# A change to a kernel

A Trainium2 kernel in raw Bass. Each change is traced through the code before it is run; then its result is given, and at the end why.

## The inputs

From the reference program:

~~~python
D_MODEL = 1024
BATCH = 1
SEQ = 512
DEPTH = 2
N_MIXERS = 2
N_SSD_LAYERS = (DEPTH + N_MIXERS - 1) // N_MIXERS
N_LRU_LAYERS = DEPTH // N_MIXERS
SSD_EXPAND = 2
SSD_D_INNER = SSD_EXPAND * D_MODEL
SSD_HEADDIM = 64
SSD_HEADS = SSD_D_INNER // SSD_HEADDIM
SSD_GROUPS = 4
SSD_HPG = SSD_HEADS // SSD_GROUPS
SSD_D_STATE = 128
SSD_CONV = 4
SSD_CHUNK = 128
SSD_CONV_DIM = SSD_D_INNER + 2 * SSD_GROUPS * SSD_D_STATE
SSD_IN_DIM = SSD_D_INNER + SSD_CONV_DIM + SSD_HEADS
LRU_WIDTH = 1280
LRU_HEADS = 10
LRU_BLOCK = LRU_WIDTH // LRU_HEADS
LRU_CONV = 4
LRU_C = 8.0
D_FF = 4 * D_MODEL
FFN_CONV = 3
EPS = 1e-6
N_EVEN = (DEPTH + 1) // 2
N_ODD = DEPTH // 2
HGRN_DIM = D_MODEL // 2
HGRN_HEAD_DIM = 128
HGRN_HEADS = HGRN_DIM // HGRN_HEAD_DIM
HGRN_CHUNK = 64
S5_DIM = D_MODEL - HGRN_DIM
S5_GROUP = 16
S5_GROUPS = S5_DIM // S5_GROUP
S5_STATE = 64
S5_DT_MIN = 1e-3
S5_DT_MAX = 1e-1
EVEN_IN = 4 * HGRN_DIM + S5_DIM
MLA_HEADS = 8
MLA_Q_RANK = 384
MLA_KV_RANK = 256
def setup_inputs(seed=0):
    out = dict(first_inputs(seed))
    for name, value in second_inputs(seed + 1).items():
        if name != "x":
            out[name + "_2"] = value
    return out
def setup_inputs(seed=0):
    import zlib
    import numpy as np
    out = dict(_drawn_inputs(seed))
    spreads = {}
    factors = {'ssd_conv_b': 3.292,
     'lru_b_gx': 8.0,
     'lru_b_ga': 8.0,
     'lru_b_out': 3.267,
     'ffn_conv_b': 3.815,
     'norm_mix_g_2': 6.161,
     'norm_ffn_g_2': 5.36,
     'final_norm_g_2': 8.309,
     'hgrn_lb_logits_2': 3.295,
     'hgrn_norm_g_2': 8.0,
     's5_a_re_2': 64.0,
     's5_a_im_2': 64.0,
     's5_log_dt_2': 64.0,
     's5_b_re_2': 64.0,
     's5_b_im_2': 64.0,
     's5_c_re_2': 64.0,
     's5_c_im_2': 64.0,
     's5_b_glu_2': 46.584,
     'mla_q_norm_g_2': 8.0,
     'mla_kv_norm_g_2': 8.0,
     'ffn_conv_b_2': 7.817}
    for name, (base, spread) in spreads.items():
        noise = np.random.default_rng([zlib.crc32(name.encode()), seed]).standard_normal(out[name].shape)
        drawn = base * np.exp(spread * noise) if base else spread * noise
        out[name] = __import__('jax').numpy.asarray(drawn.astype(out[name].dtype))
    for name, factor in factors.items():
        out[name] = (out[name] * factor).astype(out[name].dtype)
    return out
~~~

## The kernel

This version passes the check below. Parts that the changes do not touch are left out, as marked.

~~~python
import math
from contextlib import ExitStack
import numpy as np
import concourse.bass as bass
from concourse import mybir
from concourse.alu_op_type import AluOpType as ALU
ACT = mybir.ActivationFunctionType
F32 = mybir.dt.float32
F32R = mybir.dt.float32r
I32 = mybir.dt.int32
AX = mybir.AxisListType
P = 128
T = 512
D = 1024
KD = D // P
NC = T // P
# ... lines 17 to 25 left out
HG = 4
# ... lines 27 to 30 left out
RING = 5
# ... lines 32 to 35 left out
COLUMNS = [
# ... lines 37 to 40 left out
    ("lb", 8), ("hgrn_g", 4), ("s5_are", 16), ("s5_aim", 16), ("s5_logdt", 16), ("s5_d", 4), ("b_glu", 4),
# ... lines 42 to 49 left out
LRU_ORDER = [("lru_a", 5, 1024), ("lru_g0", 1, 512), ("lru_b", 2, 1024), ("lru_g1", 1, 512), ("lru_c", 2, 1024),
             ("lru_g2", 1, 512), ("lru_d", 1, 1024), ("lru_g3", 1, 512), ("lru_e", 2, 1024), ("lru_g4", 1, 512),
             ("lru_f", 8, 1024)]
# ... lines 53 to 58 stand in the diff
    *LRU_ORDER, ("lru_out", 16, 640),
    ("f1_up0", 32, 1024), ("f1_dn0", 16, 1024), ("f1_up1", 32, 1024), ("f1_dn1", 16, 1024),
    ("ev_in", 20, 1024), ("glu", 2, 1024), ("ev_out", 8, 1024),
# ... lines 62 to 65 left out
UNIT0, WIDTH, _n = {}, [], 0
for _name, _k, _w in SEGMENTS:
    UNIT0[_name] = _n
    WIDTH += [_w] * _k
    _n += _k
UNITS = _n
TILES = [
# ... lines 73 to 76 left out
    ("ev_in", 20, 1, 1), ("glu", 4, 1, 2), ("ev_out", 8, 1, 1),
    ("f2_up0", 24, 1, 1), ("f2_dn0", 8, 2, 1), ("f2_up1", 20, 1, 1), ("f2_dn1", 8, 2, 1),
    ("od_in", 7, 1, 1), ("uqr", 4, 1, 2), ("uqn", 8, 1, 2), ("uk", 8, 1, 4), ("uv", 8, 1, 4), ("od_out", 8, 1, 1),
    ("f3_up0", 24, 1, 1), ("f3_dn0", 8, 2, 1), ("f3_up1", 20, 1, 1), ("f3_dn1", 8, 2, 1),
]
WIDE = {"ev_in", "od_in", *(f"f{f}_up{a}" for f in range(4) for a in range(2))}
# ... lines 83 to 88 stand in the diff
    PART0[_name] = _n
    for _t in range(_k):
        _banks = BANKS.get(_name, range(4))
# ... lines 92 to 112 left out
    def link(self, ins):
        self(ins)
        self.sync()
        return self.n
def build_program(nc, dram, out_dram):
    ctx = ExitStack()
    with ctx:
        KB = 1024
# ... lines 121 to 130 left out
        BIG, M_, H_ = place["big"], place["m"], place["h"]
        def at(name, offset, shape, dt=F32):
            return nc.alloc_sbuf_tensor_at(name, list(shape), dt, offset=offset)
# ... lines 134 to 146 left out
        raw = at("raw", place["raw"], [P, RING, 1024])
# ... lines 148 to 155 left out
        ipre = at("ipre", place["ipre"], [P, T])
# ... lines 157 to 180 left out
        bn = at("bn", M_, [P, NC, P])
        ent = at("ent", M_ + 2 * KB, [P, 3, 512])
        xdd = at("xdd", M_ + 8 * KB, [P, 2, 512])
        xb_hi = at("xb_hi", M_, [P, 3, T], F32R)
        xb_lo = at("xb_lo", M_ + 6 * KB, [P, 3, T], F32R)
# ... lines 186 to 194 left out
        ev = at("ev", BIG, [P, 20, T])
        lbv = at("lbv", M_ + 15 * KB, [P, 6, 4])
        seg64 = at("seg64", M_ + 12 * KB, [P, T])
# ... lines 198 to 209 stand in the diff
        tab = at("tab", M_, [P, 2, S5T, S5L])
        ttmp = at("ttmp", BIG + 72 * KB, [P, 2, S5T, 32])
        braw = at("braw", M_ + 8 * KB, [P, 2, S5T, 16])
        pb = [at("pb0", place["nacc"], [P, 2, S5T, 16]), at("pb1", place["ipre"], [P, 2, S5T, 16])]
# ... lines 214 to 218 left out
        cw = [[at("cw00", BIG + 72 * KB, [P, 8, 5, 32]), at("cw01", BIG + 77 * KB, [P, 8, 5, 32])],
              [at("cw10", BIG + 82 * KB, [P, 8, 5, 32]), at("cw11", H_ + 8 * KB, [P, 8, 5, 32])]]
        zt = at("zt", H_ + 13 * KB, [P, P])
        wb = at("wb", BIG + 16 * KB, [P, 2, S5T, P])
        magt = at("magt", H_ + 24 * KB, [P, 4, 2, 4, S5L])
# ... lines 224 to 263 left out
        bank = [ctx.enter_context(nc.psum_tensor(f"bank{b}", [P, T], F32)) for b in range(8)]
        def sem(name):
            return ctx.enter_context(nc.semaphore(name))
        w_in = [sem(f"w_in{s}") for s in range(RING)]
# ... lines 268 to 275 left out
        n_sq, n_mm, n_rms, n_inv, n_t, n_hi, n_lo = (sem("n_" + s) for s in ("sq", "mm", "rms", "inv", "t", "hi", "lo"))
        s_sq, s_acc, s_mm, s_rms, s_inv = (sem("s_" + s) for s in ("sq", "acc", "mm", "rms", "inv"))
        p_hi, p_lo, b_t, x_new = (sem("p_" + s) for s in ("high", "low", "t", "x"))
        def w(eng, s, v):
            wait(eng, s, v)
        def split_hi(u):
# ... lines 282 to 288 left out
            act.activation(whi[:, s, 0:WIDTH[u]], raw[:, s, 0:WIDTH[u]], ACT.Copy).then_inc(hi_done, 1)
        class Stage:
# ... lines 291 to 293 left out
            def bank(self, t):
                return bank[PLACE[self.name, t][0]]
            def free(self, t):
                return bank_free[PLACE[self.name, t][0]]
            def split_ahead(self, k):
                split_hi(self.u0 + k + RING)
            def unit_ready(self, eng, k):
                w(eng, done, UNIT_END[self.u0 + k])
            def tile_ready(self, eng, t):
                w(eng, done, self.part0 + (t + 1) * self.q)
# ... lines 304 to 306 left out
            def freed(self, eng, t):
                b, n = PLACE[self.name, t]
                w(eng, bank_free[b], n + 1)
            def all_freed(self, eng, banks):
                for b in banks:
                    w(eng, bank_free[b], USED[self.name][b])
            def pe_tile(self, pe, t, rhs, ready=None):
                self.pe_start(pe, t)
                out = self.bank(t)[:]
                kt = 0
                n = sum(self.ks)
                for q, blocks in enumerate(self.ks):
                    u = self.u0 + t * self.q + q
                    s = u % RING
                    w(pe, split_done, u + 1)
                    for b in range(blocks):
                        if ready is not None:
                            ready(kt)
                        hi, lo = rhs(kt)
                        wh, wl = whi[:, s, b * P:b * P + P], wlo[:, s, b * P:b * P + P]
                        pe.matmul(out, wh, hi, start=kt == 0, stop=False)
                        pe.matmul(out, wh, lo, start=False, stop=False)
                        last = pe.matmul(out, wl, hi, start=False, stop=kt == n - 1)
                        kt += 1
                    last.then_inc(done, 1)
# ... lines 332 to 364 left out
        stage = {name: Stage(name, KS.get(name, (8,)), q, p) for name, _, q, p in TILES}
        def col(name, k=0, n=1):
            c = COL[name] + k
            if isinstance(c, int):
                return cols[:, c:c + n]
            return cols[:, bass.ds(c, n)]
        class Norm:
            count = dict(sq=0, mm=0, rms=0, t=0, hi=0)
            def __init__(self, K, src, gain, n, mode, hi=None, lo=None, squared=None):
                c = Norm.count
                self.squared = squared or src
                self.K, self.src, self.gain, self.n, self.mode = K, src, gain, n, mode
                self.hi, self.lo = hi, lo
                self.sq0, self.m0, self.r0, self.t0, self.h0 = c["sq"], c["mm"], c["rms"], c["t"], c["hi"]
                c["sq"] += K
                c["mm"] += K
                c["rms"] += 1
                c["t"] += K
                if mode == "split":
                    c["hi"] += K
            def square(self, act, ready, n):
                act.wait_ge(ready, n)
                w(act, n_mm, self.m0 - 1)
                act.activation(sqb[:, self.sq0 % 2, :], self.squared(0), ACT.Square).then_inc(n_sq, 1)
            def root(self, act):
                act.wait_ge(n_mm, self.m0 + 1)
                w(act, n_inv, self.r0)
                act.activation(rms[:], bank[7][:], ACT.Ln, bias=eps[:], scale=1.0 / self.n).then_inc(n_rms, 1)
                act.wait_ge(n_rms, self.r0 + 1)
                w(act, n_t, self.t0)
                act.activation(inv[:], rms[:], ACT.Exp, scale=-0.5).then_inc(n_inv, 1)
            def high(self, act):
                act.wait_ge(n_t, self.t0 + 1)
                act.activation(self.hi(0), ntmp[:, self.t0 % 2, :], ACT.Copy).then_inc(n_hi, 1)
            def pe(self, pe):
                for k in range(self.K):
                    w(pe, n_sq, self.sq0 + k + 1)
                    pe.matmul(bank[7][:], ones[:], sqb[:, (self.sq0 + k) % 2, :], start=k == 0,
                              stop=k == self.K - 1).then_inc(n_mm, 1)
            def scaled(self, dve, ready, n):
                dve.wait_ge(ready, n)
                dve.wait_ge(n_inv, self.r0 + 1)
                w(dve, n_lo, self.h0 - 1)
                dve.scalar_tensor_tensor(out=ntmp[:, self.t0 % 2, :], in0=self.src(0), scalar=self.gain(0), in1=inv[:],
                                         op0=ALU.mult, op1=ALU.mult).then_inc(n_t, 1)
            def low(self, dve):
                dve.wait_ge(n_hi, self.h0 + 1)
                dve.tensor_tensor(self.lo(0), ntmp[:, self.t0 % 2, :], self.hi(0).bitcast(F32), ALU.subtract).then_inc(n_lo, 1)
            def lo_ready(self, pe, k):
                w(pe, n_lo, self.h0 + k + 1)
# ... lines 415 to 424 left out
        class Stat:
# ... lines 426 to 429 left out
            def square(self, act, k, src):
                if k == 0:
                    w(act, s_acc, 6 * self.i)
                elif k == 1:
                    w(act, s_mm, self.i)
                else:
                    w(act, s_acc, 6 * self.i + max(k - 2, 1))
                act.activation(sqb[:, k % 2, :], src, ACT.Square).then_inc(s_sq, 1)
            def root(self, act, dst):
                act.wait_ge(s_mm, self.i + 1)
                w(act, s_inv, self.i)
                act.activation(rms[:], bank[7][:], ACT.Ln, bias=eps[:], scale=1.0 / D).then_inc(s_rms, 1)
                act.wait_ge(s_rms, self.i + 1)
                act.activation(dst, rms[:], ACT.Exp, scale=-0.5).then_inc(s_inv, 1)
# ... lines 444 to 451 left out
            def pe(self, pe):
                pe.wait_ge(s_acc, 6 * self.i + 6)
                w(pe, s_rms, self.i)
                pe.matmul(bank[7][:], ones[:], nacc[:], start=True, stop=False)
                pe.wait_ge(s_sq, 8 * self.i + 8)
                pe.matmul(bank[7][:], ones[:], sqb[:, 1, :], start=False, stop=True).then_inc(s_mm, 1)
# ... lines 458 to 476 left out
        class Pre:
# ... lines 478 to 484 left out
            def act_high(self, act, k):
                act.activation(h_hi[:, k, :], self.x(k), ACT.Copy, scale=self.gain(k)).then_inc(p_hi, 1)
# ... lines 487 to 529 left out
        class FFN:
# ... lines 531 to 543 left out
            def pe(self, pe):
                for a in range(2):
                    up, dn = self.up[a], self.dn[a]
                    if a == 0:
                        self.norm.pe_first(pe, [(up, t) for t in range(3)])
                    for t in range(3 if a == 0 else 0, 2 * self.pairs[a]):
                        up.pe_tile(pe, t, rhs_h)
                    for t in range(KD):
                        dn.pe_tile(pe, t, lambda kt: (act_hi[:, kt, :], act_lo[:, kt, :]),
                                   (lambda kt: up.freed(pe, 2 * kt + 1)) if t == 0 else None)
            def act(self, act, down=None):
                func = ACT.Gelu_apprx_tanh if self.kind == "gelu" else ACT.Silu
                for a in range(2):
                    up, dn, prev = self.up[a], self.dn[a], self.prev[a]
                    for j in range(self.pairs[a]):
# ... lines 559 to 562 left out
                        act.activation(bg[:], tg[:, e, :], ACT.Identity, bias=self.prm_col(j + prev, 3),
                                       scale=self.prm_col(j + prev, 2)).then_inc(self.tap, 1)
                        up.split_ahead(2 * j)
                        act.wait_ge(self.cv, n + 1)
                        act.activation(tg[:, e, :], bg[:], func).then_inc(up.free(2 * j), 1)
                        if self.taps == 2:
                            act.wait_ge(self.u, i * 2 + 2)
                            act.activation(bv[:], tv[:, e, :], ACT.Identity, bias=self.prm_col(j + prev, 7),
                                           scale=self.prm_col(j + prev, 6)).then_inc(self.tap, 1)
# ... lines 572 to 579 left out
            def dve(self, dve, after=None):
                for a in range(2):
                    up, dn, prev = self.up[a], self.dn[a], self.prev[a]
                    def low(j):
                        dve.wait_ge(self.hi, self.p0 + j + prev + 1)
                        dve.tensor_tensor(act_lo[:, j, :], up.bank(2 * j + 1)[:], act_hi[:, j, :].bitcast(F32),
                                          ALU.subtract).then_inc(up.free(2 * j + 1), 1)
# ... lines 587 to 598 left out
                    for j in range(self.pairs[a]):
# ... lines 600 to 602 left out
                        dve.tensor_tensor(tg[:, e, :], bg[:], ipre[:], ALU.mult).then_inc(self.u, 1)
# ... lines 604 to 618 left out
                    for t in range(KD):
                        dn.tile_ready(dve, t)
                        dst = (xT if onto_x else mT)[:, t, :]
                        if onto_x or a == 1:
                            dve.tensor_tensor(dst, dn.bank(t)[:], dst, ALU.add).then_inc(dn.free(t), 1)
                        else:
                            dve.tensor_copy(dst, dn.bank(t)[:]).then_inc(dn.free(t), 1)
# ... lines 626 to 655 left out
        def residual_pre_dve(dve, st, pre):
            for t in range(KD):
                st.tile_ready(dve, t)
                dve.tensor_tensor(xT[:, t, :], xT[:, t, :], st.bank(t)[:], ALU.add).then_inc(st.free(t), 1)
# ... lines 660 to 670 left out
        Norm.count = dict(sq=NX, mm=SSD_G, rms=SSD_G, t=NX, hi=NX)
# ... lines 672 to 676 left out
        def chunk(t3, c):
            return t3[:, c * P:(c + 1) * P]
# ... lines 679 to 854 left out
        def ssd_act(act, own):
# ... lines 856 to 896 left out
            for t in range(24):
                dt_step(t)
                act.wait_ge(s_u, t + 1)
                act.activation(st.bank(t)[:], ctap[:, t % 2, :], ACT.Identity, bias=col("ssd_conv", t * 5 + 4),
                               scale=col("ssd_conv", t * 5 + 3)).then_inc(s_tap, 1)
# ... lines 902 to 908 left out
            def exps(i):
                for e in range(2):
                    h = 2 * i + e
                    act.wait_ge(p_cs, h + 1)
                    act.activation(bank[4 + e][:], bank[4 + e][:], ACT.Exp).then_inc(p_E, 1)
                act.wait_ge(p_c2, i + 1)
                w(act, p_om, i)
                act.activation(ec[:], bank[6][:], ACT.Exp).then_inc(p_ec, 1)
            def z_tanh_of(i):
                act.wait_ge(z_scaled, i + 1)
                w(act, z_gate, i)
                act.activation(zr[:], zt.bank(i)[:], ACT.Tanh, scale=0.5).then_inc(z_tanh, 1)
                zt.split_ahead(i)
            def square(j):
                g, k = j // 4, j % 4
                act.wait_ge(p_g, j + 1)
                if k < 2:
                    w(act, gn_mm, g)
                else:
                    act.wait_ge(gn_acc, 2 * g + k - 1)
                act.activation(sqg[:] if k else nacc[:], xbc[:, j, :], ACT.Square).then_inc(gn_sq, 1)
            def inverse(g):
                act.wait_ge(gn_mm, g + 1)
                act.activation(bank[6][:], bank[6][:], ACT.Ln, bias=eps[:], scale=1.0 / 512).then_inc(gn_ln, 1)
                act.wait_ge(gn_ln, g + 1)
                act.wait_ge(g_ent, 3 * min(g + 2, SSD_G))
                act.activation(bank[7][:], bank[6][:], ACT.Exp, scale=-0.5).then_inc(gn_inv, 1)
# ... lines 936 to 958 left out
        def ssd_dve(dve, own):
# ... lines 960 to 963 left out
            dve.tensor_tensor(x, st.bank(0)[:], ipre[:], ALU.mult).then_inc(st.free(0), 1)
# ... lines 965 to 1019 left out
            for t in range(24):
# ... lines 1021 to 1031 left out
                dve.tensor_tensor(ctap[:, t % 2, :], b[:], ipre[:], ALU.mult).then_inc(s_u, 1)
# ... lines 1033 to 1051 left out
            def z_scale(i):
                b = zt.bank(i)[:]
                zt.tile_ready(dve, i)
                dve.tensor_tensor(b, b, ipre[:], ALU.mult).then_inc(z_scaled, 1)
# ... lines 1056 to 1059 left out
            def gated(i):
                dve.wait_ge(z_gate, i + 1)
                dve.wait_ge(p_ev, i + 1)
                dve.scalar_tensor_tensor(out=xbc[:, i, :], in0=xbc[:, i, :], scalar=0.5, in1=zt.bank(i)[:], op0=ALU.mult,
                                         op1=ALU.mult).then_inc(zt.free(i), 1)
# ... lines 1065 to 1107 left out
            for t in range(KD):
                so.tile_ready(dve, t)
                dve.tensor_copy(mT[:, t, :], so.bank(t)[:]).then_inc(so.free(t), 1)
# ... lines 1111 to 1156 left out
        def lru_act(act, own):
# ... lines 1158 to 1162 left out
            def tanhs(g):
                st = l_gate[g]
                for t in range(4):
                    h, b = 2 * g + t // 2, st.bank(t)[:]
                    st.tile_ready(act, t)
                    if t % 2 == 0:
                        act.activation(b, b, ACT.Tanh, bias=col("lru_bgx", h), scale=0.5).then_inc(l_sg, 1)
                    else:
                        act.activation(ga[:, h, :], b, ACT.Tanh, bias=col("lru_bga", h), scale=0.5).then_inc(st.free(t), 1)
# ... lines 1172 to 1175 left out
            def decay(k):
                l_gate[k // 2].freed(act, 2 * (k % 2) + 1)
                own.link(act.activation(lth[:, k, :], ga[:, k, :], ACT.Tanh, bias=lam8[:, 1, k:k + 1],
                                        scale=lam8[:, 1, k:k + 1]))
                act.activation(ga[:, k, :], ga[:, k, :], ACT.Exp, bias=lam8[:, 0, k:k + 1],
                               scale=lam8[:, 0, k:k + 1]).then_inc(l_a, 1)
            def root(k):
                act.wait_ge(l_q, k + 1)
                act.activation(lth[:, k, :], lth[:, k, :], ACT.Sqrt, scale=0.25).then_inc(l_s, 1)
            def gelu(k):
                act.wait_ge(l_u, NL + k + 1)
                act.activation(ybr[:, k, :], ybr[:, k, :], ACT.Gelu_apprx_tanh, bias=col("lru_by", k)).then_inc(l_y, 1)
# ... lines 1188 to 1191 left out
            for j in range(NL):
# ... lines 1193 to 1200 left out
                act.activation(st.bank(t)[:], ltap[:, j % 2, 3:T + 3], ACT.Identity, bias=col("lru_conv", 5 * j + 4),
                               scale=col("lru_conv", 5 * j + 3)).then_inc(l_tap, 1)
# ... lines 1203 to 1248 left out
        def lru_dve(dve, own):
            own.link(dve.memset(ltap[:, :, 0:3], 0.0))
            norm1.stat.inverse_ready(dve)
            def scale_x(j):
# ... lines 1253 to 1255 left out
                dve.tensor_tensor(b, b, ipre[:], ALU.mult).then_inc(l_u, 1)
            def scale_y(k):
                st, t = l_in[NL + k]
                st.tile_ready(dve, t)
                dve.tensor_tensor(ybr[:, k, :], st.bank(t)[:], ipre[:], ALU.mult).then_inc(st.free(t), 1)
                st.freed(dve, t)
                dve.engine_nop().then_inc(l_u, 1)
            def conv(j):
# ... lines 1264 to 1266 left out
                for n in (1, 2, 3):
# ... lines 1268 to 1271 left out
                    else:
                        ins.then_inc(st.free(t), 1)
                st.freed(dve, t)
                dve.engine_nop().then_inc(l_x, 1)
            def gated(g):
                st = l_gate[g]
                for e in range(2):
# ... lines 1279 to 1281 left out
                    dve.scalar_tensor_tensor(out=xbr[:, k, :], in0=st.bank(2 * e)[:], scalar=1.0, in1=xbr[:, k, :],
                                             op0=ALU.add, op1=ALU.mult).then_inc(st.free(2 * e), 1)
# ... lines 1284 to 1349 left out
            for t in range(KD):
                so.tile_ready(dve, t)
                dve.tensor_scalar(mT[:, t, :], so.bank(t)[:], col("lru_bout", t), None, ALU.add).then_inc(so.free(t), 1)
        e_u, e_lb, e_f, e_ln, e_b, e_eb, e_q, e_enb, e_kd, e_d, e_k2e, e_k2 = (
            sem("e_" + s) for s in ("scaled", "lb", "f", "ln", "b", "eb", "q", "enb", "kd", "d", "k2e", "k2"))
        e_tr, e_vn, e_at, e_am, e_ds, e_st, e_o, e_og = (sem("e_" + s) for s in ("tr", "vn", "at", "am", "ds", "st", "o", "og"))
        v_in, v_prm, v_exp, v_bb, v_ca, v_tr, v_wb, v_k0p, v_cp = (
            sem("v_" + s) for s in ("in", "prm", "exp", "bb", "ca", "tr", "wb", "k0p", "cp"))
        v_bu, v_mm, v_v, v_w, v_om, v_s, v_y = (sem("v_" + s) for s in ("bu", "mm", "v", "w", "om", "s", "y"))
        v_ex, v_wd, v_u = (sem("v_" + s) for s in ("ex", "wd", "u"))
# ... lines 1360 to 1366 stand in the diff
        ffn2 = FFN(2, (12, 10), "silu", "ffn2_0", ffn_pre2)
        norm3 = pre("mix_g2", 1)
# ... lines 1369 to 1377 stand in the diff
                w(pe, e_vn, h)
                for c in range(NC):
                    pe.transpose(chunk(bank[4], c), chunk(ev[:, 8 + h, :], c), ident[:])
                for c in range(NC):
                    last = pe.transpose(chunk(bank[5], c), chunk(k2[:, h, :], c), ident[:])
                last.then_inc(e_tr, 1)
                w(pe, e_am, h)
                w(pe, e_kd, h + 1)
                w(pe, e_q, h + 1)
                for c in range(NC):
# ... lines 1388 to 1402 stand in the diff
                for c in range(2):
                    for j in range(4):
# ... lines 1405 to 1430 stand in the diff
                        o = bank[4 + r][:, (4 * c + j) * S5L:(4 * c + j + 1) * S5L]
                        last = pe.matmul(o, wb[:, c, 4 * j + r, :], up[:, 4 * j + r, m * S5L:(m + 1) * S5L], start=True,
                                         stop=True)
                last.then_inc(v_bu, 1)
            def direct(r):
                pe.matmul(bank[r][:], zt[:], ev[:, 0, :], start=True, stop=False)
# ... lines 1437 to 1509 left out
            for t in range(3, 8):
                eo.pe_tile(pe, t, rhs_h)
# ... lines 1512 to 1517 left out
        def even_act(act, own):
            st = stage["ev_in"]
            for e in range(2):
                rows, cols16 = slice(64 * e, 64 * e + 64), slice(16 * e, 16 * e + 16)
                act.dma_start(braw[rows], dram["s5_b"][rows, :, :, cols16]).then_inc(v_in, 16)
                act.dma_start(ccp[0][rows], dram["s5_c"][rows, :, :, cols16]).then_inc(v_in, 16)
            act.wait_ge(e_lb, 1)
# ... lines 1525 to 1534 stand in the diff
                        act.activation(bcum[:, h, :], bcum[:, h, :], ACT.Ln).then_inc(e_ln, 1)
                if t == 15:
                    for h in range(HG):
                        act.wait_ge(e_b, h + 1)
                        act.activation(kd[:, h, :], bcum[:, h, :], ACT.Exp).then_inc(e_eb, 1)
# ... lines 1540 to 1547 stand in the diff
                    act.activation(s5c[:, 5:7, :], s5c[:, 5:7, :], ACT.Sin).then_inc(v_exp, 1)
                if t == 6:
                    for k in range(4):
                        st.freed(act, k)
                    for a in range(4):
                        for r in range(4):
                            act.dma_start(up[32 * a:32 * a + 32, r:S5T:4, :],
                                          ev[32 * r:32 * r + 32, 0:4, a * P:a * P + P]).then_inc(v_u, 16)
            def wide_b(a):
                if a == 0:
                    act.wait_ge(e_enb, HG)
                    act.wait_ge(e_k2, HG)
                act.wait_ge(v_bb, a + 2)
                for c in range(2):
                    for e in range(2):
                        last = act.activation(ew[c][:, :, 3 - a, 16 * e:16 * e + 16], pb[a % 2][:, c], ACT.Copy,
                                              scale=half[:, e:e + 1])
                last.then_inc(v_ex, 1)
            def wide_c(a):
                if a:
                    act.wait_ge(v_ca, a)
                for c in range(2):
                    for k in range(2):
                        for e in range(2):
                            last = act.activation(cw[c][k][:, :, a, 16 * e:16 * e + 16], ccp[a][:, c, 8 * k:8 * k + 8, :],
                                                  ACT.Copy, scale=half[:, e:e + 1])
                last.then_inc(v_ex, 1)
            def turned_back(r):
# ... lines 1576 to 1593 stand in the diff
            turned_back(0)
            turned_back(1)
            for c in range(2):
# ... lines 1597 to 1600 left out
            hnorm[3].high(act)
            turned_back(3)
            act.wait_ge(n_lo, hnorm[3].h0 + 1)
# ... lines 1604 to 1623 left out
            for t in range(4):
# ... lines 1625 to 1627 left out
                act.activation(st.bank(t)[:], st.bank(t)[:], ACT.Sigmoid, bias=col("b_glu", t)).then_inc(u_sg, 1)
# ... lines 1629 to 1634 left out
        def even_dve(dve, own):
# ... lines 1636 to 1651 left out
            norm2.stat.inverse_ready(dve)
            def by_step(t):
                return t.rearrange("p (k a) -> p k a", a=4)
# ... lines 1655 to 1667 stand in the diff
                                           ALU.mult, ALU.add))
                dve.tensor_scalar(ev[:, 4 + h, :], bcum[:, h, :], -1.0, 1.0, ALU.mult, ALU.add).then_inc(e_f, 1)
            for t in range(4):
                scale(t)
            s5_angles(dve, own)
            for t in range(4, 9):
                scale(t)
# ... lines 1675 to 1677 left out
            for t in range(9, 12):
                scale(t)
            for h in range(HG):
                dve.wait_ge(e_ln, h + 1)
                own.sync()
                dve.tensor_tensor_scan(out=bcum[:, h, :], data0=seg64[:], data1=bcum[:, h, :], initial=0.0, op0=ALU.mult,
                                       op1=ALU.add).then_inc(e_b, 1)
                dve.wait_ge(e_b, h + 1)
# ... lines 1686 to 1738 stand in the diff
            hnorm[1].low(dve)
            hnorm[2].scaled(dve, e_og, 3)
            gated(3)
            hnorm[2].low(dve)
            turned_back(0)
            hnorm[3].scaled(dve, e_og, 4)
            turned_back(1)
            turned_back(2)
            hnorm[3].low(dve)
# ... lines 1748 to 1765 left out
            def s5_body(m):
                first = m == 0
                for r in range(4):
                    u = m * 4 + r
                    src = bank[4 + r][:].rearrange("p (c j l) -> p c j l", c=2, j=4)
                    w(dve, v_bu, u + 1)
                    w(dve, v_v, u * 2)
                    for n in range(2):
                        dve.tensor_tensor(mm[:, n], wide(tab[:, n, r:S5T:4, :]), src, ALU.mult).then_inc(v_mm, 1)
# ... lines 1775 to 1812 left out
            for t in range(4):
# ... lines 1814 to 1816 left out
                dve.tensor_tensor(by_step(zo(t)[:]), zf[:, t, :].rearrange("p (a k) -> p k a", a=4),
                                  st.bank(t)[:].rearrange("p (a k) -> p k a", a=4), ALU.mult).then_inc(st.free(t), 1)
# ... lines 1819 to 1866 left out
        def s5_pool(pool):
# ... lines 1868 to 1879 left out
            def first():
# ... lines 1881 to 1888 left out
            def doubled(d):
# ... lines 1890 to 1895 left out
                if 2 * d == S5L:
                    pool.engine_nop().then_inc(v_bb, 1)
            def times(n):
                return q(n).unsqueeze(2).broadcast_to((P, S5T, 16))
            def turn(dst, src, re, im, sign, done):
                products((dst[:, 0], src[:, 0], times(re)), (ptmp[:, 0], src[:, 1], times(im)),
                         (dst[:, 1], src[:, 1], times(re)), (ptmp[:, 1], src[:, 0], times(im)))
# ... lines 1903 to 1907 left out
            def input_matrix():
                pool.wait_ge(v_prm, 2)
                pool.wait_ge(v_in, 64)
                pool.wait_ge(s_mm, norm2.stat.i + 1)
                products((pb[0][:, 0], braw[:, 0], times(10)), (ptmp[:, 0], braw[:, 1], times(11)),
                         (pb[0][:, 1], braw[:, 0], times(11)), (ptmp[:, 1], braw[:, 1], times(10)))
# ... lines 1914 to 1920 stand in the diff
                    turn(pb[a % 2], pb[(a - 1) % 2], 8, 9, 1, v_bb)
                pool.wait_ge(e_at, 2)
                for a in range(1, 5):
                    turn(ccp[a], ccp[a - 1], 8, 9, -1, v_ca)
            return first, doubled, input_matrix, powers
# ... lines 1926 to 1928 left out
        SQ0, MM0, RMS0, T0, HI0 = (Norm.count[k] for k in ("sq", "mm", "rms", "t", "hi"))
# ... lines 1930 to 1933 left out
        SCALE = 192.0 ** -0.5
# ... lines 1935 to 1957 left out
        def pack_turned(eng):
            eng.wait_ge(n_hi, HI0 + 10)
            eng.wait_ge(n_lo, HI0 + 10)
            for half_, src in enumerate((qr_hi, qr_lo)):
                for n in range(2):
                    for j in range(4):
                        row, a, b = 64 * half_ + 32 * n, turned_tile(j), turned_tile(4 + j)
                        eng.dma_start(qp[row:row + 32, a:b + 1:b - a, :].bitcast(F32),
                                      src[32 * j:32 * j + 32, :, n, :].bitcast(F32)).then_inc(a_dma, 16)
        def mla_pe(pe):
# ... lines 1968 to 1974 left out
            last.then_inc(n_mm, 1)
            pe.wait_ge(n_sq, SQ0 + 5)
            pe.matmul(bank[6][:], ones[:], sq4[:, 3, :], start=True, stop=False)
            pe.matmul(bank[6][:], ones[:], nacc[:], start=False, stop=True).then_inc(n_mm, 1)
# ... lines 1979 to 1996 left out
            def scores(n):
# ... lines 1998 to 2009 left out
                pe.matmul(chunk(bank[2 + n % 4], b), mask_r[:], ident_r[:], start=False, stop=True).then_inc(a_s, 1)
# ... lines 2011 to 2039 left out
        def mla_act(act, own):
            st = stage["od_in"]
            act.dma_start(pos_i[:], dram["positions"].broadcast_to((P, T))).then_inc(a_pos, 16)
            for t in range(7):
# ... lines 2044 to 2047 left out
                if t >= 2:
# ... lines 2049 to 2051 left out
                    act.activation(hi, od[:, k, :], ACT.Copy, scale=gain(k)).then_inc(n_hi, 1)
                    act.activation(sq4[:, k, :] if k < 4 else nacc[:], od[:, k, :], ACT.Square).then_inc(n_sq, 1)
            for n, (b, width) in enumerate(((7, 384), (6, 256))):
                act.wait_ge(n_mm, MM0 + n + 1)
                act.activation(bank[b][:], bank[b][:], ACT.Ln, bias=eps[:], scale=1.0 / width).then_inc(n_rms, 1)
            act.wait_ge(n_rms, RMS0 + 2)
            act.activation(inv[:], bank[7][:], ACT.Exp, scale=-0.5).then_inc(n_inv, 1)
            act.activation(invk[:], bank[6][:], ACT.Exp, scale=-0.5).then_inc(n_inv, 1)
# ... lines 2060 to 2079 left out
            for t in range(8):
                st.tile_ready(act, t)
                act.activation(vT[:, t % 4, 512 * (t // 4):512 * (t // 4) + 512], st.bank(t)[:], ACT.Copy,
                               scale=invc[:, t % 4:t % 4 + 1]).then_inc(st.free(t), 1)
# ... lines 2084 to 2088 left out
            for n in range(NA + 2):
                if n < NA:
# ... lines 2091 to 2093 left out
                    act.activation(prb[:, n % 2, 0:L], bank[2 + n % 4][:, 0:L], ACT.Exp, bias=stat[:, 1, n:n + 1],
                                   scale=SCALE, accum_out=stat[:, 2, n:n + 1]).then_inc(a_p, 1)
# ... lines 2096 to 2103 left out
        def mla_dve(dve, own):
# ... lines 2105 to 2112 left out
            def scale(t):
                st.tile_ready(dve, t)
                dve.tensor_tensor(od[:, t, :], st.bank(t)[:], ipre[:], ALU.mult).then_inc(st.free(t), 1)
# ... lines 2116 to 2148 left out
            for m in range(2):
# ... lines 2150 to 2152 left out
                dve.tensor_tensor(c1, r1[:], cos, ALU.mult).then_inc(ur.free(m), 1)
                own(dve.tensor_tensor(b, r2[:], sin, ALU.mult))
                dve.tensor_tensor(c2, r2[:], cos, ALU.mult).then_inc(ur.free(2 + m), 1)
# ... lines 2156 to 2168 left out
            def scaled_halves(st, t0, h0, factor, hi, lo):
                def low(t):
                    dve.wait_ge(n_hi, h0 + t + 1)
                    dve.tensor_tensor(lo[:, t, :], st.bank(t)[:], hi[:, t, :].bitcast(F32), ALU.subtract)\
                        .then_inc(st.free(t), 1)
# ... lines 2174 to 2206 left out
        def _(sp):
            def load(name, k):
                u = UNIT0[name] + k
# ... lines 2210 to 2216 stand in the diff
            load("ssd_xbc", 1)
            sp.dma_start(cols[:, NGAIN:NCOL], dram["columns"][:, NGAIN:NCOL]).then_inc(c_rest, 16)
            for k in range(2, 24):
                load("ssd_xbc", k)
            for name, units, width in SEGMENTS[2:]:
                for k in range(units):
                    if (name, k) == ("od_out", 1):
                        pack_turned(sp)
                    if (name, k) == ("ev_out", 3):
                        for r in range(4):
                            sp.wait_ge(v_cp, 4 + r + 1)
                            for a in range(4 if r < 3 else 2):
                                y_back(sp, r, a)
                    load(name, k)
            for k in range(KD):
                sp.wait_ge(x_out, k + 1)
                sp.dma_start(out_dram[:, k, :], xT[:, k, :]).then_inc(out_sem, 16)
            sp.wait_ge(out_sem, 16 * KD)
        @block_ctx.gpsimd
        def _(pool):
# ... lines 2237 to 2374 left out
            first, doubled, input_matrix, powers = s5_pool(pool)
# ... lines 2376 to 2404 left out
        def _(act):
            own = Chain(act, act_own)
            for k in range(KD // 2):
                act.dma_start(xT[:, 2 * k:2 * k + 2, :], dram["x"][:, 2 * k:2 * k + 2, :]).then_inc(x_in[k], 16)
# ... lines 2409 to 2555 left out
def kernel(**inputs):
# ... lines 2557 to 2560 left out
    dram = {}
    for name, v in arrays.items():
        dram[name] = nc.dram_tensor(f"in_{name}", v.shape, mybir.dt.from_np(v.dtype), kind="ExternalInput").ap()
# ... lines 2564 to 2568 left out
~~~

## The check

Each version is built for the chip and then run in the instruction-level simulator with its race detector on. The run must end, and the outputs must be finite and agree with the reference within bounds. A version can fail by a data race, a semaphore race, a deadlock, NaN or inf, wrong values, a read of memory that it has not written, or a refusal by the build. The simulator fills memory that was never written with NaN and refuses most reads of bytes that still belong to an earlier tile.

## Change 1, to the kernel above

~~~diff
--- before.py
+++ after.py
@@ -53,6 +53,7 @@
 SOURCE = {"lru_a": ("lru_in", 10), "lru_b": ("lru_in", 15), "lru_c": ("lru_in", 17), "lru_d": ("lru_in", 19),
           "lru_e": ("lru_in", 0), "lru_f": ("lru_in", 2), **{f"lru_g{g}": ("lru_gate", g) for g in range(5)},
           "uqr": ("uq", 4), "uqn": ("uq", 0)}
+EV_ORDER = (*range(12), *range(16, 20), *range(12, 16))
 SEGMENTS = [
     ("ssd_dt", 1, 1024), ("ssd_xbc", 24, 1024), ("ssd_z", 16, 1024), ("ssd_out", 16, 1024),
     ("f0_up0", 32, 1024), ("f0_dn0", 16, 1024), ("f0_up1", 32, 1024), ("f0_dn1", 16, 1024),
@@ -83,6 +84,7 @@
 PART0, UNIT_END, PLACE, USED = {}, [], {}, {}
 BANKS = {"ssd_dt": (3,), "ssd_z": (0, 1), "ssd_out": (4, 5, 0, 1), **{_name: range(6) for _name in WIDE}, **{f"lru_g{_g}": (4, 5, 6, 7) for _g in range(5)},
          "uqn": (4, 5, 0, 2, 1, 3),
+         "ev_in": (*range(6), *range(6), 0, 1, 4, 5, 2, 3, 2, 3),
          "ev_out": (4, 5, 6, 3), "lru_b": (1, 2), "lru_c": (3, 0), "lru_d": (1,), "lru_e": (2, 3)}
 _n, _used = 0, [0] * 8
 for _name, _k, _q, _p in TILES:
@@ -198,12 +200,12 @@
         bcum = at("bcum", BIG + 40 * KB, [P, 4, T])
         kd = at("kd", BIG + 48 * KB, [P, 4, T])
         k2 = at("k2", BIG + 56 * KB, [P, 4, T])
-        attT = at("attT", H_ + 8 * KB, [P, 2, T])
-        vN = at("vN", H_ + 12 * KB, [P, 2, T])
+        attT = [at("attT0", M_ + 12 * KB, [P, T]), at("attT1", H_ + 10 * KB, [P, T])]
+        vN = [at("vN0", BIG + 16 * KB, [P, T]), at("vN1", H_ + 14 * KB, [P, T])]
         kN = at("kN", BIG + 72 * KB, [P, 2, T])
-        stS = at("stS", H_ + 24 * KB, [P, 2, 7, P])
+        stS = [at("stS0", M_ + 8 * KB, [P, 7, P]), at("stS1", H_ + 28 * KB, [P, 7, P])]
         dec = at("dec", M_ + 15 * KB + 512, [P, 4, 8])
-        otmp = at("otmp", M_ + 8 * KB, [P, 2, T])
+        otmp = [at("otmp0", H_ + 8 * KB, [P, T]), at("otmp1", H_ + 12 * KB, [P, T])]
         s5c = at("s5c", M_ + 14 * KB, [P, 16, S5T])
         half = at("half", M_ + 15 * KB + 896, [P, 2])
         up = at("up", BIG + 64 * KB, [P, S5T, P])
@@ -1360,7 +1362,7 @@
         pool_own = sem("pool_own")
         u_y, u_hi, u_lo, u_sg, u_ohi, u_olo = (sem("u_" + s) for s in ("y", "hi", "lo", "sg", "ohi", "olo"))
         norm2 = pre("mix_g2", 0, ffn_post1)
-        hnorm = [Norm(1, (lambda k, h=h: otmp[:, h % 2, :]), (lambda k, h=h: col("hgrn_g", h)), P, "split",
+        hnorm = [Norm(1, (lambda k, h=h: otmp[h % 2][:]), (lambda k, h=h: col("hgrn_g", h)), P, "split",
                       (lambda k, h=h: h_hi[:, h, :]), (lambda k, h=h: h_lo[:, h, :]),
                       squared=(lambda k, h=h: bank[2 + h % 2][:])) for h in range(HG)]
         ffn_pre2 = pre("ffn_g2", 0)
@@ -1369,9 +1371,9 @@
         def even_pe(pe):
             st = stage["ev_in"]
             norm2.pe_first(pe, [(st, t) for t in range(3)])
-            for t in range(3, 20):
+            for t in range(3, 18):
                 st.pe_tile(pe, t, rhs_h)
-            def head_in(h):
+            def head_turned(h):
                 if h == 0:
                     st.all_freed(pe, (4, 5))
                 w(pe, e_k2, h + 1)
@@ -1388,15 +1390,31 @@
                     last = pe.matmul(chunk(bank[6], c), chunk(kd[:, h, :], c), chunk(ev[:, 12 + h, :], c), start=True,
                                      stop=True)
                 last.then_inc(e_at, 1)
+            def head_products(h):
                 if h == 0:
-                    st.all_freed(pe, (0, 1, 2, 3))
+                    st.all_freed(pe, (0, 1))
                 w(pe, e_vn, h + 1)
                 w(pe, e_st, 7 * h)
                 for n in range(8):
                     r = slice(64 * (n % 2), 64 * (n % 2) + 64)
                     last = pe.matmul(chunk(bank[n % 2], n // 2), kN[r, h % 2, n // 2 * P:n // 2 * P + P],
-                                     vN[r, h % 2, n // 2 * P:n // 2 * P + P], start=True, stop=True)
+                                     vN[h % 2][r, n // 2 * P:n // 2 * P + P], start=True, stop=True)
                 last.then_inc(e_ds, 1)
+            def head_out(h):
+                if h < 2:
+                    st.all_freed(pe, (2 + h,))
+                w(pe, e_am, h + 1)
+                w(pe, e_st, 7 * h + 7)
+                w(pe, e_og, h - 1)
+                w(pe, n_mm, hnorm[0].m0 + h - 1)
+                o = bank[2 + h % 2]
+                for c in range(NC):
+                    pe.matmul(chunk(o, c), chunk(vN[h % 2], c), chunk(attT[h % 2], c), start=True, stop=False)
+                    for n in (2 * c, 2 * c + 1):
+                        if n:
+                            last = pe.matmul(o[:, 64 * n:64 * n + 64], stS[h % 2][:, n - 1, :],
+                                             ev[:, 12 + h, 64 * n:64 * n + 64], start=False, stop=n % 2 == 1)
+                last.then_inc(e_o, 1)
             def turned(r):
                 if r == 0:
                     w(pe, v_ex, 4)
@@ -1405,26 +1423,23 @@
                         last = pe.transpose(chunk(bank[TURN[r][c]], j), ew[c][:, 4 * j + r].rearrange("p a b -> p (a b)"),
                                             ident[:])
                 last.then_inc(v_tr, 1)
-            head_in(0)
-            head_in(1)
-            for h in range(HG):
-                w(pe, e_am, h + 1)
-                w(pe, e_st, 7 * h + 7)
-                w(pe, e_og, h - 1)
-                w(pe, n_mm, hnorm[0].m0 + h - 1)
-                o = bank[2 + h % 2]
-                for c in range(NC):
-                    pe.matmul(chunk(o, c), chunk(vN[:, h % 2, :], c), chunk(attT[:, h % 2, :], c), start=True, stop=False)
-                    for n in (2 * c, 2 * c + 1):
-                        if n:
-                            last = pe.matmul(o[:, 64 * n:64 * n + 64], stS[:, h % 2, n - 1, :],
-                                             ev[:, 12 + h, 64 * n:64 * n + 64], start=False, stop=n % 2 == 1)
-                last.then_inc(e_o, 1)
-                if h == HG - 1:
+            head_turned(0)
+            st.pe_tile(pe, 18, rhs_h)
+            head_products(0)
+            head_turned(1)
+            st.pe_tile(pe, 19, rhs_h)
+            head_out(0)
+            head_products(1)
+            hnorm[0].pe(pe)
+            for h in range(1, HG):
+                if h + 1 < HG:
+                    head_turned(h + 1)
+                head_out(h)
+                if h + 1 < HG:
+                    head_products(h + 1)
+                else:
                     turned(0)
                 hnorm[h].pe(pe)
-                if h + 2 < HG:
-                    head_in(h + 2)
             def s5_in(m, r):
                 for j in range(4):
                     for c in range(2):
@@ -1525,10 +1540,14 @@
             act.activation(lbv[:, 0:2, :], lbv[:, 0:2, :], ACT.Exp).then_inc(e_lb, 1)
             act.activation(s5c[:, 0, :], col("s5_logdt", 0, S5T), ACT.Exp).then_inc(v_exp, 1)
             for t in range(20):
-                if t // 4 in (1, 4):
-                    act.wait_ge(e_u, t % 4 + 1 + 4 * (t // 16))
-                    act.activation(ev[:, t, :], st.bank(t)[:], ACT.Sigmoid if t < 8 else ACT.Silu).then_inc(st.free(t), 1)
-                st.split_ahead(t)
+                if t // 4 == 3:
+                    st.split_ahead(t)
+                if t // 4 in (1, 3):
+                    act.wait_ge(e_u, t % 4 + 1 + 4 * (t // 12))
+                    act.activation(ev[:, t if t < 8 else 4 + t, :], st.bank(t)[:],
+                                   ACT.Sigmoid if t < 8 else ACT.Silu).then_inc(st.free(t), 1)
+                if t // 4 != 3:
+                    st.split_ahead(t)
                 if t == 11:
                     for h in range(HG):
                         act.wait_ge(e_f, h + 1)
@@ -1540,8 +1559,9 @@
                         own(act.activation(dec[:, h, :], bcum[:, h, 63:T:64], ACT.Exp))
                         act.wait_ge(e_d, h + 1)
                         act.activation(k2[:, h, :], k2[:, h, :], ACT.Exp).then_inc(e_k2e, 1)
-                        act.wait_ge(e_q, h + 1)
-                        act.activation(kd[:, h, :], bcum[:, h, :], ACT.Exp, scale=-1.0).then_inc(e_enb, 1)
+                if t >= 16:
+                    act.wait_ge(e_q, t - 15)
+                    act.activation(kd[:, t - 16, :], bcum[:, t - 16, :], ACT.Exp, scale=-1.0).then_inc(e_enb, 1)
                 if t == 3:
                     act.wait_ge(v_prm, 1)
                     act.activation(s5c[:, 4, :], s5c[:, 2, :], ACT.Exp).then_inc(v_exp, 1)
@@ -1576,18 +1596,18 @@
                 act.wait_ge(v_tr, r + 1)
                 act.activation(wb[:, 0, r:S5T:4, :], bank[TURN[r][0]][:].rearrange("p (j n) -> p j n", j=4),
                                ACT.Copy).then_inc(v_wb, 1)
+            hnorm[0].square(act, e_o, 1)
+            hnorm[0].root(act)
             wide_b(0)
             wide_b(1)
-            hnorm[0].square(act, e_o, 1)
-            hnorm[0].root(act)
-            wide_b(2)
             hnorm[1].square(act, e_o, 2)
             hnorm[0].high(act)
             hnorm[1].root(act)
-            wide_b(3)
+            wide_b(2)
             hnorm[2].square(act, e_o, 3)
             hnorm[1].high(act)
             hnorm[2].root(act)
+            wide_b(3)
             hnorm[3].square(act, e_o, 4)
             hnorm[2].high(act)
             hnorm[3].root(act)
@@ -1655,13 +1675,13 @@
             def scale(t):
                 st.tile_ready(dve, t)
                 b = st.bank(t)[:]
-                if t // 4 in (1, 4):
+                if t // 4 in (1, 3):
                     dve.tensor_tensor(b, b, ipre[:], ALU.mult).then_inc(e_u, 1)
                 elif t < 4:
                     dve.tensor_tensor(ev[:, t, :].rearrange("p (a k) -> p k a", a=4), by_step(b), by_step(ipre[:]),
                                       ALU.mult).then_inc(st.free(t), 1)
                 else:
-                    dve.tensor_tensor(ev[:, t, :], b, ipre[:], ALU.mult).then_inc(st.free(t), 1)
+                    dve.tensor_tensor(ev[:, t if t < 12 else t - 4, :], b, ipre[:], ALU.mult).then_inc(st.free(t), 1)
             def forget(h):
                 st.freed(dve, 4 + h)
                 own.link(dve.tensor_scalar(bcum[:, h, :], ev[:, 4 + h, :], lbv[:, 3, h:h + 1], lbv[:, 0, h:h + 1],
@@ -1686,53 +1706,63 @@
                 b3 = bcum[:, h, :].rearrange("p (c l) -> p c l", l=64)
                 dve.tensor_tensor(k2[:, h, :].rearrange("p (c l) -> p c l", l=64), b3[:, :, 63:64].broadcast_to((P, 8, 64)),
                                   b3, ALU.subtract).then_inc(e_d, 1)
-            for t in range(12, 16):
-                scale(t)
-            for h in range(HG):
+                scale(12 + h)
+            own.link(dve.memset(attT[0][:], 0.0))
+            def head_decayed(h):
+                scale(16 + h)
                 dve.wait_ge(e_eb, h + 1)
-                st.freed(dve, 12 + h)
+                st.freed(dve, 16 + h)
                 dve.tensor_tensor(ev[:, 12 + h, :], ev[:, 12 + h, :], kd[:, h, :], ALU.mult).then_inc(e_q, 1)
+                dve.wait_ge(e_k2e, h + 1)
+                dve.tensor_tensor(k2[:, h, :], k2[:, h, :], ev[:, 4 + h, :], ALU.mult).then_inc(e_k2, 1)
                 dve.wait_ge(e_enb, h + 1)
                 dve.tensor_tensor(kd[:, h, :], kd[:, h, :], ev[:, 4 + h, :], ALU.mult).then_inc(e_kd, 1)
-                dve.wait_ge(e_k2e, h + 1)
-                dve.tensor_tensor(k2[:, h, :], k2[:, h, :], ev[:, 4 + h, :], ALU.mult).then_inc(e_k2, 1)
-                scale(16 + h)
-            own.link(dve.memset(attT[:], 0.0))
-            dve.wait_ge(v_bb, 2)
-            def head_states(h):
+            def head_copies(h):
                 dve.wait_ge(e_tr, h + 1)
                 w(dve, e_o, h - 1)
-                own(dve.tensor_copy(vN[:, h % 2, :], bank[4][:]))
+                own(dve.tensor_copy(vN[h % 2][:], bank[4][:]))
                 dve.tensor_copy(kN[:, h % 2, :], bank[5][:]).then_inc(e_vn, 1)
                 dve.wait_ge(e_at, h + 1)
-                dve.copy_predicated(attT[:, h % 2, :].rearrange("p (c l) -> p c l", c=NC),
+                dve.copy_predicated(attT[h % 2][:].rearrange("p (c l) -> p c l", c=NC),
                                     pair_mask[:].unsqueeze(1).broadcast_to((P, NC, P)),
                                     bank[6][:].rearrange("p (c l) -> p c l", c=NC)).then_inc(e_am, 1)
+            def head_states(h):
                 dve.wait_ge(e_ds, h + 1)
                 for n in range(7):
                     src = chunk(bank[n % 2], n // 2)
                     if n == 0:
-                        dve.tensor_copy(stS[:, h % 2, 0, :], src).then_inc(e_st, 1)
+                        dve.tensor_copy(stS[h % 2][:, 0, :], src).then_inc(e_st, 1)
                     else:
                         dve.wait_ge(e_st, 7 * h + n)
-                        dve.scalar_tensor_tensor(out=stS[:, h % 2, n, :], in0=stS[:, h % 2, n - 1, :],
+                        dve.scalar_tensor_tensor(out=stS[h % 2][:, n, :], in0=stS[h % 2][:, n - 1, :],
                                                  scalar=dec[:, h, n:n + 1], in1=src, op0=ALU.mult,
                                                  op1=ALU.add).then_inc(e_st, 1)
             def gated(h):
                 dve.wait_ge(n_sq, hnorm[h].sq0 + 1)
-                st.freed(dve, 16 + h)
-                dve.tensor_tensor(otmp[:, h % 2, :], ev[:, 16 + h, :], bank[2 + h % 2][:], ALU.mult).then_inc(e_og, 1)
+                st.freed(dve, 12 + h)
+                dve.tensor_tensor(otmp[h % 2][:], ev[:, 16 + h, :], bank[2 + h % 2][:], ALU.mult).then_inc(e_og, 1)
             def turned_back(r):
                 dve.wait_ge(v_tr, r + 1)
                 dve.tensor_copy(wb[:, 1, r:S5T:4, :], bank[TURN[r][1]][:].rearrange("p (j n) -> p j n", j=4))\
                     .then_inc(v_wd, 1)
+            head_decayed(0)
+            head_decayed(1)
+            dve.wait_ge(v_bb, 2)
+            head_copies(0)
+            head_decayed(2)
             head_states(0)
+            st.tile_ready(dve, 19)
+            own.link(dve.memset(attT[1][:], 0.0))
+            head_copies(1)
+            head_decayed(3)
             head_states(1)
             gated(0)
+            head_copies(2)
             head_states(2)
             hnorm[0].scaled(dve, e_og, 1)
             gated(1)
             hnorm[0].low(dve)
+            head_copies(3)
             head_states(3)
             hnorm[1].scaled(dve, e_og, 2)
             gated(2)
@@ -1914,7 +1944,8 @@
                 sums((pb[0][:, 0], pb[0][:, 0], ptmp[:, 0], ALU.add), (pb[0][:, 1], pb[0][:, 1], ptmp[:, 1], ALU.subtract))
                 pool.engine_nop().then_inc(v_bb, 1)
             def powers():
-                pool.wait_ge(e_u, 8)
+                stage["ev_in"].freed(pool, 18)
+                stage["ev_in"].freed(pool, 19)
                 for a in range(1, 4):
                     if a >= 2:
                         pool.wait_ge(v_ex, a - 1)
@@ -2210,7 +2241,8 @@
                 if u >= RING:
                     sp.wait_ge(done, UNIT_END[u - RING])
                 array, first = SOURCE.get(name, (name, 0))
-                sp.dma_start(raw[:, u % RING, 0:WIDTH[u]], dram[array][first + k]).then_inc(w_in[u % RING], 16)
+                n = EV_ORDER[k] if name == "ev_in" else first + k
+                sp.dma_start(raw[:, u % RING, 0:WIDTH[u]], dram[array][n]).then_inc(w_in[u % RING], 16)
             sp.dma_start(cols[:, 0:NGAIN], dram["columns"][:, 0:NGAIN]).then_inc(c_in, 16)
             load("ssd_dt", 0)
             load("ssd_xbc", 0)
~~~

### Trace

1. Hunks in order.
- `EV_ORDER`: DRAM source order for `ev_in` units, 0-11, 16-19, 12-15.
- `BANKS["ev_in"]`: twenty banks, ending 0,1,4,5,2,3,2,3.
- Buffers: `attT`, `vN`, `stS` and `otmp` split in two and moved into M_, H_ and BIG+16K.
- `hnorm`: indexes the `otmp` list.
- PE: `head_in` becomes `head_turned` and `head_products`, plus `head_out`; tiles 18 and 19 are interleaved.
- ACT loop: gates at t 12-15, the e_enb exponentials at t 16-19; `wide_b` calls are moved.
- DVE: `scale` remapped; `head_decayed`, `head_copies`, `head_states` reordered; k2 now comes before kd.
- Pool `powers`: waits for tiles 18 and 19 to be freed instead of e_u 8.
- `load`: uses `EV_ORDER`.

2. Mapping. Tile 12 loads unit 16. ACT writes `ev[:, 4 + t]`, so 16..19, and waits e_u `t % 4 + 1 + 4 * (t // 12)`, which is 1..4 and then 5..8. Tiles 16..19 go through `scale` to ev 12..15. `gated` reads ev 16+h after `st.freed(dve, 12 + h)`, and the q product waits `st.freed(dve, 16 + h)`. The names agree.

3. Banks. The "ev_in" key stands after the WIDE expansion, so it wins. Tile 14 (bank 4) follows tile 10; 15 (bank 5) follows 11; 16 (bank 2) follows 8; 18 follows 16; 19 (bank 3) follows 17. `head_turned(0)` waits for banks 4 and 5, freed by ACT for tiles 14 and 15. `head_products(0)` waits for 0 and 1, `head_out(0)` for bank 2 and `head_out(1)` for bank 3. Every reuse has its free.

4. Deadlock at the first head? DVE `head_decayed(0)`: tile 16 done, e_eb 1 and e_k2e 1 from ACT t=15, e_enb 1 from ACT t=16 after e_q 1. `split_ahead(16)` can need only tile 16, which precedes `head_turned(0)` on PE. Then e_k2 1 and e_kd 1 release `head_turned(0)`, and tile 18 needs bank 2 from `scale(16)`. `head_decayed(1)` needs only tile 17. DVE then waits v_bb 2 and runs `head_copies(0)`, on e_tr 1 and e_at 1. `head_decayed(2)` needs tile 18, issued before `head_products(0)`. No cycle.

5. Middle and last trips. `head_states(0)` needs e_ds 1, which needs e_vn 1: given. `head_turned(1)` has e_k2 2, e_kd 2, e_am 1, and tile 19 follows. DVE waits tile 19, copies head 1 and runs `head_decayed(3)`; ACT t=19 gives e_enb 4. `head_out(1)` needs `scale(19)`, e_am 2 and e_st 14. `head_copies(2)` needs e_tr 3 and e_o 1, both earlier on PE. `head_copies(3)` needs e_tr 4, issued after `hnorm[1].pe`, whose n_sq comes after `wide_b(1)`; that needs v_bb 3 from Pool, released by tile 19's free. `turned(0)` needs v_ex 4 from `wide_b(3)`, after `hnorm[2].root`, and `hnorm[2].pe` precedes `turned(0)`. It closes without a hang.

6. Moved buffers in M_. attT0 at M_+12K is seg64's place; the memset follows all four scans, and each scan's e_b is waited by DVE. stS0 takes M_+8K to M_+11.5K, over braw (2 KiB); braw's reader is `input_matrix`, and `dve.wait_ge(v_bb, 2)` stands before the first head copy. The same place held `otmp` before, so nothing longer-lived is newly covered.

7. vN0 at BIG+16K is ev tile 8, read only by the head 0 transposes; `head_copies(0)` waits e_tr 1. It also lies under `wb[:, 0, 0:4]`. ACT's `turned_back(0)` waits v_tr 1, and `turned(0)` is issued after `head_out(2)`, the last vN0 reader; the Trainium skill's TensorE page says MATMULs start and complete in program order. Ordered.

8. H_ buffers. attT1, vN1, stS1 and both `otmp` lie where h_hi and h_lo feed `rhs_h` (pages 4-7 of each, if 16 KiB each). The first write is the attT1 memset, after `st.tile_ready(dve, 19)`. `zt` at H_+13K and `cw11` at H_+8K now overlie `otmp`; the writer of `zt` and the calls of `wide_c` are left out. ACT's `wait_ge(n_lo, hnorm[3].h0 + 1)` would cover later writes; earlier ones cannot be judged.

9. Pool. `pb1` sits on `ipre`. The last `ipre` reader is `scale(19)`, which frees bank 3; `freed(pool, 19)` covers it, and 12-18 precede it on DVE. Sound.

10. The swap in `head_decayed`. Before: q, then kd product (reads ev 4+h), then k2 product with `.then_inc(e_k2, 1)`. So e_k2 4 meant that both readers of ev 4..7 were behind. Now the k2 product raises e_k2, and only afterwards `dve.tensor_tensor(kd[:, h, :], kd[:, h, :], ev[:, 4 + h, :], ALU.mult).then_inc(e_kd, 1)` reads ev 4+h. Who relies on the old meaning? `head_turned` waits both e_k2 and e_kd, fine. `wide_b(0)` is unchanged: `act.wait_ge(e_enb, HG)`, `act.wait_ge(e_k2, HG)`, v_bb 2, then it writes `ew`.

11. Where is `ew`? Its allocation is left out. By its slices each of two parts is 16*4*32*4 = 8 KiB. bcum (BIG+40K) is released by e_enb 4. The e_k2 wait must release something else: k2 itself is still to be transposed by PE (e_tr), kd is still read by PE (e_at), ev 8..15 feed PE, ev 16..19 await `gated`, ev 0..3 feed the `up` DMAs, and M_ and H_ hold tab, states and norms. What e_k2 4 released is ev 4..7, exactly 8 KiB at BIG+8K. So `ew` very probably covers ev 7.

12. Does anything else order the h=3 kd product before `wide_b(0)`? ACT at t=19 raises e_enb 4, which starts that product. ACT then waits e_o 1 (`head_out(0)`: e_am 1, e_st 7) and `hnorm[0].root` on n_mm (PE after `head_products(1)`: e_vn 2, from `head_copies(1)`, which precedes `head_decayed(3)`). v_bb 2 is early, and v_bb 3 hangs on `scale(19)`, also before the product. The first PE wait on e_kd 4 is in `head_turned(3)`, after `hnorm[0].pe`. None reaches e_kd 4, so ACT's write of `ew` and DVE's read of ev 7 are unordered.

13. Weighing. Mapping, banks, counts and the visible aliases close, and no wait cycle appears. The one fault found is the weakened meaning of e_k2 under `wide_b(0)`; it rests on the inferred place of `ew`, and in time the product may well finish first, but no semaphore says so. The forecast is a data race between ACT and DVE on SBUF.

Verdict before the run: it fails with a data race (chance of passing: 36 in 100).

### Result

The version failed with a data race.

~~~text
RaceCondition: Single-core race (core 0)
WRITE(ew1_140) without proper synchronization with prior op READ(ev_109) which is DVE instruction #1224, but this WRITE is only synchronized with DVE instructions through #1223.
Prior Instruction I-23962 : DVE TensorTensor wait:S[e_enb]>=4 out=[dt.float32@kd_113_set+1536:[[2048, 128], [1, 512]]] in=[dt.float32@kd_113_set+1536:[[2048, 128], [1, 512]], dt.float32@ev_109_set+3584:[[10240, 128], [1, 512]]] op=AluOpType.mult  update:S[e_kd]++1
Current Instruction I-19942 : ACT Activation out=[dt.float32@ew1_140_set+96:[[2048, 128], [128, 16], [1, 16]]] in=[dt.float32@pb0_131_set+256:[[512, 128], [1, 256]], 0, dt.float32@half_126_set:[[2, 128], [1, 1]], 0] func=ActivationFunctionType.Copy 
~~~

## Trying a fix

Steps 10 to 12 found this fault. The prior read of `ev_109` at +3584, tile 7, is the h=3 kd product raising `e_kd`; the write of `ew1_140` is `wide_b(0)`, ordered only through DVE #1223. It must also wait for `e_kd` 4.

~~~diff
--- before.py
+++ after.py
@@ -1578,4 +1578,5 @@
                     act.wait_ge(e_enb, HG)
                     act.wait_ge(e_k2, HG)
+                    act.wait_ge(e_kd, HG)
                 act.wait_ge(v_bb, a + 2)
                 for c in range(2):
~~~

Count 4 of `e_kd` completes the last printed read of ev 4..7 before `ew` is written. ACT has already raised `e_enb` 4, and `head_decayed(3)` needs nothing that ACT gives after `wide_b(0)`, so the wait adds no cycle. The swapped product order stays. The risk is a second fault: `otmp` now lies under `cw11` and `zt`, whose writers or their waits are left out. That keeps the forecast moderate. Chance of passing: 66 in 100.

The patched version passed the check.

The patched version passed, with no race or hang reported; it was not run on a chip. The patch cures the fault and keeps the swapped product order. The retained `e_k2` wait adds no order, as `e_kd` 4 follows every `k2` product on DVE. Given up is any overlap of ACT's first `ew` writes with the last `kd` product. Putting `kd` before `k2` again would also order them, but undo that swap.

## Why change 1 failed

The fault is a completion count whose meaning changed. In the passing kernel the `kd` product stood before the `k2` product on DVE, so `e_k2` 4 covered both reads of each ev tile.

The deciding rule is in the Trainium skill's overview: engines synchronize only through semaphores, and unsynced access to the same memory is a real hazard. On a chip, `kd` could be computed from overwritten bytes; whether its timing ever does so is not run.

The trace in hindsight. Step 10 decided it by seeing that `e_k2` no longer covers the `kd` product, and step 12 ruled out the other wait chains. Step 11 rested on a left-out allocation: "`ew` very probably covers ev 7". The message settles that for `ew1`; the place of the other `ew` part stays unshown. Step 4's remark on what `split_ahead` can need and step 8's H_ layout rested on left-out lines. Step 8's "pages 4-7 of each" is too wide even with 16 KiB for each: from H_+16K up only `stS1` stands, at H_+28K, so it covers no more than pages 6 and 7 of the second buffer. The pass of the patched version does not show that layout; it shows that the simulator met no hang and reported no race.

To carry over. When two instructions on one engine are swapped, check every wait on the semaphore of the one that used to come later, since its count no longer covers the reads and writes of the other. Look for bytes that another engine then uses under another name.
